# A change to a kernel

A Trainium2 kernel in Tile. Each change is traced through the code before it is run; then its result is given, and at the end why.

## The inputs

From the reference program:

~~~python
D_MODEL = 1024
BATCH = 1
SEQ = 128
DEPTH = 4
DEC_BATCH = 1
DEC_SEQ = 512
PAST_LEN = 128
GRID_W = 64
N_MIXERS = 4
N_FNET = (DEPTH + 3) // 4
N_ATTN = (DEPTH + 2) // 4
N_POOL = (DEPTH + 1) // 4
N_GMLP = DEPTH // 4
N_GROUPS = 4
GROUP_W = D_MODEL // N_GROUPS
HEAD_DIM = 128
N_Q_HEADS = D_MODEL // HEAD_DIM
N_KV_HEADS = 2
Q_PER_KV = N_Q_HEADS // N_KV_HEADS
Q_W = N_Q_HEADS * HEAD_DIM
KV_W = N_KV_HEADS * HEAD_DIM
QKV_W = Q_W + 2 * KV_W
Q_BLOCK = 128
ROPE_THETA = 10000.0
POOL_HALF = (1, 2, 4, 8)
CHUNK = 128
GMLP_W = 2 * D_MODEL
GMLP_GROUPS = 4
GMLP_GW = GMLP_W // GMLP_GROUPS
D_FF = ((8 * D_MODEL // 3 + 127) // 128) * 128
ALPHA = (2 * DEPTH) ** 0.25
BETA = (8 * DEPTH) ** -0.25
LN_EPS = 1e-6
kernel_name = "hybrid_diffusion_prefix_trunk_step"
F32 = jnp.float32
~~~

The reference program's inputs, by name, type and shape:

~~~text
x_prompt: float32 [1, 128, 1024]
x_sample: float32 [1, 512, 1024]
cache_k: float32 [1, 1, 128, 2, 128]
cache_v: float32 [1, 1, 128, 2, 128]
c: float32 [1, 1024]
c_ctx: float32 [1024]
w_mod: float32 [4, 1024, 6144]
b_mod: float32 [4, 6144]
ln_g: float32 [4, 2, 1024]
ln_b: float32 [4, 2, 1024]
ffn_w_up: float32 [4, 1024, 5632]
ffn_conv_w: float32 [4, 3, 2816]
ffn_conv_b: float32 [4, 2816]
ffn_w_down: float32 [4, 2816, 1024]
fnet_w_o: float32 [1, 1024, 1024]
attn_w_qkv: float32 [1, 1024, 1536]
attn_q_norm: float32 [1, 128]
attn_k_norm: float32 [1, 128]
attn_w_o: float32 [1, 1024, 1024]
pool_w: float32 [1, 4, 256, 256]
pool_scale: float32 [1, 1024]
gmlp_w_in: float32 [1, 1024, 4096]
gmlp_b_in: float32 [1, 4096]
gmlp_ln_g: float32 [1, 2048]
gmlp_ln_b: float32 [1, 2048]
gmlp_w_s: float32 [1, 4, 128, 128]
gmlp_b_s: float32 [1, 4, 128]
gmlp_w_o: float32 [1, 2048, 1024]
~~~

## The kernel

This version passes the check below. Parts that the changes do not touch are left out, as marked.

~~~python
import math
import types
from contextlib import ExitStack
import numpy as np
import concourse.bass as bass
import concourse.tile as tile
from concourse import mybir
F32 = mybir.dt.float32
F32R = mybir.dt.float32r
AF = mybir.ActivationFunctionType
ALU = mybir.AluOpType
AX = mybir.AxisListType
D = 1024
NK = 8
TS = 512
TP = 128
T = TS + TP
DEPTH = 4
DFF = 2816
NJ = DFF // 128
ALPHA = (2 * DEPTH) ** 0.25
EPS = 1e-6
EPS_POST = EPS / (ALPHA * ALPHA)
NQ = 8
NKV = 2
POOL_HALF = (1, 2, 4, 8)
NGRP = 4
GMW = 2 * D
HALVES = ((0, 256), (256, 640), (0, 384), (384, 640))
HW = 384
SEGS = (((0, 256, 0),), ((256, 512, 0), (512, 640, 1)), ((0, 384, 0),), ((384, 512, 0), (512, 640, 1)))
FFN_CHUNKS = {None: ((0, 7), (7, 14), (14, 22)), 3: ((0, 6), (6, 11), (11, 15), (15, 22))}
SKEW = {None: 7, 2: 6, 3: 6, 1: 6, 0: 6}
KEEP = {None: 4, (0, 0): 3, (1, 1): 5, (3, 1): 5, (1, 0): 3, (3, 0): 5}
MOD32 = (2, 0)
SPLIT = {None: 6, 3: 11, 2: 4, 1: 7}
SPLIT_POOL = {None: False, 0: 1}
SPLIT_AHEAD = {None: 2, 0: 0}
SPLIT_H = {None: 12, 2: 11, 1: 14, 3: 5, 0: 14}
KEPT = 2
SEVEN = {None: NJ, 3: 7}
HT = T // 2
BG = {None: 1, 0: 0.95}
A_SPLIT = 4
A_AHEAD = 1
LAG = 3
VPRE = ((0, 1), (0, 1), (0,), ())
V_AHEAD = 5
BAND_RANGE = ((0, 136), (120, 264), (248, 392), (376, 512), (512, 640))
BAND_KIND = (0, 1, 1, 2, 3)
LNT = 7
AHEAD = {None: (1, 2), (3, 0, 1): (3, 0), (3, 0, 0): (1, 1), (0, 1, 1): (0, 3), (0, 0, 0): (2, 3), (2, 1, 0): (2, 0), (3, 1, 3): (1, 3), (2, 0, 0): (1, 1), (2, 0, 1): (1, 3), (1, 0, 1): (2, 2), (2, 1, 1): (1, 0)}
AHEAD_L = 4
LN_A = {None: (8, 16, 16, 16, 16, 24, 24, 24, 32, 32, 40, 48, 48, 48, 48, 48, 56, 56, 56, 56), (0, 1): (4, 15, 20, 20, 26, 30, 30, 30, 33, 39, 45, 49, 49, 52, 53, 54, 61, 61, 62, 62), (2, 1): (6, 11, 16, 17, 21, 26, 26, 27, 33, 34, 48, 52, 57, 63, 63, 63, 63, 72, 76, 81), (0, 0): (0, 15, 15, 19, 22, 24, 26, 32, 37, 37, 48, 48, 58, 58, 59, 59, 60, 61, 70, 80), (1, 0): (5, 15, 17, 17, 17, 19, 21, 29, 29, 29, 44, 47, 51, 53, 53, 53, 58, 62, 73, 78), (1, 1): (10, 15, 15, 20, 20, 26, 30, 30, 33, 33, 47, 48, 60, 61, 61, 61, 61, 61, 61, 64), (3, 0): (9, 14, 17, 17, 20, 22, 22, 23, 26, 30, 43, 49, 49, 53, 53, 57, 57, 57, 60, 60), (3, 1): (8, 23, 23, 24, 24, 26, 30, 30, 30, 40, 41, 45, 55, 58, 60, 61, 67, 68, 68, 68)}
LN_B = {None: ((8, 1), (16, 9), (56, 1), (64, 9)), (0, 0): ((0, 1), (12, 9), (51, 1), (65, 9)), (2, 0): ((7, 1), (8, 9), (42, 1), (63, 9)), (1, 0): ((12, 1), (16, 9), (52, 1), (53, 9)), (0, 1): ((2, 1), (15, 9), (58, 1), (63, 9)), (2, 1): ((10, 9), (15, 1), (48, 1), (60, 9)), (3, 0): ((8, 1), (23, 9), (58, 9), (65, 1))}
LN_P = ((4, 1), (16, 1), (22, 4), (23, 3), (24, 1), (38, 2), (44, 2), (45, 1), (51, 1), (52, 3), (54, 1))
V_LNG = 0
V_LNB = V_LNG + DEPTH * 2 * NK
V_BMOD = V_LNB + DEPTH * 2 * NK
V_CW = V_BMOD + DEPTH * 48
V_CB = V_CW + DEPTH * 3 * NJ
V_PS = V_CB + DEPTH * NJ
V_BU = V_PS + NK
V_QG = V_BU + 16
V_KG = V_QG + 1
V_C = V_KG + 1
V_CC = V_C + NK
V_GG = V_CC + NK
V_GB = V_GG + 16
V_N = V_GB + 16
def at(d, key):
    return d.get(key, d[None])
def steps(g, n):
    for _ in range(n):
        next(g, None)
def finish(g):
    while True:
        try:
            next(g)
        except StopIteration as e:
            return e.value
class Kern:
    def __init__(self, ctx, tc, a):
        self.tc, self.nc, self.a = tc, tc.nc, a
        self.n = 0
        P = lambda name, bufs, **kw: ctx.enter_context(tc.tile_pool(name=name, bufs=bufs, **kw))
        self.cp = P("cp", 1)
        self.actp = P("actp", 18)
        self.hlp = P("hlp", 7)
        self.rawp = P("rawp", 4)
        self.tmpp = P("tmpp", 5)
        self.smp = P("smp", 2)
        PS = bass.MemoryType.PSUM
        self.mmp = P("mmp", 4, space=PS)
        self.bcp = P("bcp", 3, space=PS)
        self.stp = P("stp", 1, space=PS)
    def nm(self, s):
        self.n += 1
        return f"{s}{self.n}"
    def act(self, shape=(128, 2, T), dt=F32R):
        return self.actp.tile(list(shape), dt, tag="act", name=self.nm("act"))
    def tmp(self, shape, dt=F32):
        return self.tmpp.tile(list(shape), dt, tag="tmp", name=self.nm("tmp"))
    def raw(self, shape):
        return self.rawp.tile(list(shape), F32, tag="raw", name=self.nm("raw"))
    def small(self, tag, shape, bufs=2):
        return self.smp.tile(list(shape), F32, tag=tag, name=self.nm(tag), bufs=bufs)
    def mm(self, shape=(128, 512)):
        return self.mmp.tile(list(shape), F32, tag="mm", name=self.nm("mm"))
    def bc(self, shape=(128, 512)):
        return self.bcp.tile(list(shape), F32, tag="bc", name=self.nm("bc"))
    def st(self, shape):
        return self.stp.tile(list(shape), F32, tag="st", name=self.nm("st"))
    def load(self, dst, src):
        self.nc.sync.dma_start(dst, src)
    def unit(self, src, shape, e=None, dma=False):
        nc = self.nc
        r = self.raw(shape)
        self.load(r, src)
        hl = self.hlp.tile([128, 2] + list(shape[1:]), F32R, tag="hl", name=self.nm("hl"))
        self.halves(hl, r, e, dma)
        return hl
    def halves(self, hl, r, e=None, dma=False):
        nc = self.nc
        nc.scalar.copy(hl[:, 0], r)
        if dma:
            nc.scalar.activation(hl[:, 1], r, AF.Copy, scale=-1.0)
            nc.gpsimd.dma_start(hl[:, 1].bitcast(F32), r, accum_op=ALU.add)
        else:
            (e or nc.vector).tensor_sub(hl[:, 1], r, hl[:, 0])
    def split(self, dst, src, e=None):
        self.nc.scalar.copy(dst[:, 0], src)
        (e or self.nc.vector).tensor_sub(dst[:, 1], src, dst[:, 0])
    def mm3(self, out, lhs, rhs, start, stop, on=False):
        t = self.nc.tensor
        t.matmul(out, lhs[0], rhs[0], start=start, stop=False, skip_group_check=on)
        t.matmul(out, lhs[0], rhs[1], start=False, stop=False, skip_group_check=on)
        t.matmul(out, lhs[1], rhs[0], start=False, stop=stop, skip_group_check=on)
    def vec(self, col, n=1):
        return self.vecs[:, col:col + n]
    def table(self, f, x):
        self.nc.scalar.activation(self.small("tab", [128, 1]), x.bitcast(F32), f)
    def consts(self):
        nc, a = self.nc, self.a
        cp = self.cp
        self.vecs = cp.tile([128, V_N], F32, name="vecs")
# ... lines 147 to 149 left out
        self.identr = cp.tile([128, 128], F32R, name="identr")
        nc.scalar.copy(self.identr, idt)
        self.ident = self.identr[:, :].bitcast(F32)
        self.onesD = cp.tile([128, 1], F32, name="onesD")
        nc.vector.memset(self.onesD, 1.0 / D)
        self.ones = cp.tile([128, 128], F32, name="ones")
        nc.vector.memset(self.ones, 1.0)
        self.onesH = cp.tile([128, 1], F32, name="onesH")
        nc.vector.memset(self.onesH, 1.0 / 128)
        self.mhalf = cp.tile([128, 8], F32, name="mhalf")
        nc.vector.memset(self.mhalf, -0.5)
        self.x = cp.tile([128, NK, T], F32, name="x")
        self.cond = cp.tile([128, NK, 2], F32, name="cond")
        nc.scalar.activation(self.cond[:, :, 0], self.vec(V_C, NK), AF.Silu)
        nc.scalar.activation(self.cond[:, :, 1], self.vec(V_CC, NK), AF.Silu)
        self.condr = cp.tile([128, NK, 4], F32R, name="condr")
        nc.scalar.copy(self.condr[:, :, 0:2], self.cond)
        nc.vector.tensor_sub(self.condr[:, :, 2:4], self.cond, self.condr[:, :, 0:2])
        self.cbc = self.hlp.tile([128, 2, D], F32, tag="hl", name="cbc")
        nc.vector.memset(self.cbc[:, 0, 0:2], 0.0)
        self.aps = [cp.tile([128, T + 3], F32, name=f"ap{i}") for i in range(2)]
        self.bgq, self.bgf = [], 0.0
        self.mod = [cp.tile([128, 6, NK, 2], F32, name=f"mod{i}") for i in range(DEPTH)]
    def cond_rows(self):
        nc = self.nc
        for g in range(2):
            for i in range(2):
                ps = self.mm()
                for k in range(4):
                    nc.tensor.transpose(ps[:, 128 * k:128 * k + 128], self.cond[:, 4 * i + k, g:g + 1].to_broadcast([128, 128]),
                                        self.ident)
                nc.scalar.copy(self.cbc[:, g, 512 * i:512 * i + 512], ps)
    def mod_post(self, L, ft, n, ps, lo=None):
        nc = self.nc
        ch, kt = divmod(ft, NK)
        dst = self.mod[L][:, ch, kt:kt + n, :]
        nc.vector.tensor_tensor(out=dst, in0=ps, in1=self.vec(V_BMOD + 48 * L + ft, n).unsqueeze(2)
                                .to_broadcast([128, n, 2]), op=ALU.add)
        if lo is not None:
            nc.vector.tensor_add(dst, dst, lo)
        if ch in (1, 4):
            nc.vector.tensor_scalar(out=dst, in0=dst, scalar1=1.0, scalar2=None, op0=ALU.add)
        elif ch in (2, 5):
            nc.vector.tensor_scalar(out=dst, in0=dst, scalar1=1.0 / ALPHA, scalar2=None, op0=ALU.mult)
    def mod_mv(self, fb):
# ... lines 195 to 219 left out
        yield
    def mod_dve(self, L, f0, f1):
        nc = self.nc
        acc = self.small("macc", [128, 16, 2, 2], bufs=1)[:, 0:f1 - f0]
        for f in range(f0, f1):
            r = self.raw([128, D])
            self.load(r, self.a["wmod"][L - 1, f] if L else self.a["wmodg"][f - 40])
            for i in range(2):
                sl = slice(512 * i, 512 * i + 512)
                for g in range(2):
                    nc.vector.scalar_tensor_tensor(out=self.bc(), in0=r[:, sl], scalar=1.0, in1=self.cbc[:, g, sl],
                                                   op0=ALU.mult, op1=ALU.mult, accum_out=acc[:, f - f0, g, i:i + 1])
                yield
        nc.vector.tensor_add(acc[:, :, :, 0], acc[:, :, :, 0], acc[:, :, :, 1])
        for f in range(f0, f1, NK):
            self.mod_post(L, f, NK, acc[:, f - f0:f - f0 + NK, :, 0])
    def bg(self, n):
        self.bgf += n
        n = int(self.bgf)
        self.bgf -= n
        while n > 0 and self.bgq:
            try:
                next(self.bgq[0])
                n -= 1
            except StopIteration:
                self.bgq.pop(0)
    def bg_all(self):
        while self.bgq:
            self.bg(100)
    def m(self, L, ch, kt, g):
        return self.mod[L][:, ch, kt, g:g + 1]
    def sums_new(self, half):
        w = HALVES[half][1] - HALVES[half][0]
        S = types.SimpleNamespace(first=None, last=None, pool=True, nt=w // 128, n=0)
        if w <= 256:
            t = self.tmp([128, 2, w])
            S.s = (t[:, 0], t[:, 1])
        else:
            S.s = (self.tmp([128, w]), self.tmp([128, w]))
        return S
    def sums_add(self, S, z, t=None, scale=None, bias=None, pool=True):
        nc = self.nc
        src, kw = (z, {}) if t is None else (t, dict(scale=scale, bias=bias))
# ... lines 263 to 272 left out
    def sums_end(self, S):
        if S.last is not None:
            (self.nc.gpsimd if S.pool else self.nc.vector).tensor_add(S.s[1], S.s[1], S.last)
            S.last = None
# ... lines 277 to 307 left out
    def centre(self, MU, half, ahead):
        a, b = HALVES[half]
        ts = []
        for k in range(NK + ahead):
            if k < NK:
                t = self.small("lnt", [128, b - a], LNT)
                self.nc.vector.tensor_sub(t, self.x[:, k, a:b], MU)
                ts.append(t)
            if k >= ahead:
                yield k - ahead, ts[k - ahead]
    def ln1(self, t, R, L, which, half, k, S=None):
        nc = self.nc
        a, b = HALVES[half]
        z = self.x[:, k, a:b]
        scale = self.vec(V_LNG + 16 * L + 8 * which + k)
        bias = self.vec(V_LNB + 16 * L + 8 * which + k)
        nc.vector.tensor_mul(t, t, R)
        nc.scalar.activation(z, t, AF.Identity, scale=scale, bias=bias)
        if S is not None:
            self.sums_add(S, z, t, scale, bias, pool=False)
# ... lines 328 to 345 left out
    def late_steps(self, box):
        a, b = HALVES[0]
        for k in range(NK):
            self.split(box["h"][k][:, :, a:b], box["h32"][:, k, :])
            yield
    def late(self, box):
        steps(self.late_steps(box), 99)
    def evac(self, ps, L, ch, m, half, gate=None):
        nc = self.nc
        a, _ = HALVES[half]
        for s0, s1, g in SEGS[half]:
            sc = self.m(L, ch, m, g) if gate is None else gate[:, m, g:g + 1]
            nc.vector.scalar_tensor_tensor(out=self.x[:, m, s0:s1], in0=ps[:, s0 - a:s1 - a], scalar=sc,
                                           in1=self.x[:, m, s0:s1], op0=ALU.mult, op1=ALU.add)
    def project(self, gs, units, L, ch, after, fill=None, halves=(0, 1)):
# ... lines 361 to 364 left out
        for half in halves:
            S = self.sums_new(half)
# ... lines 367 to 386 left out
    def new_h(self):
        return [self.act() for _ in range(NK)]
    def up_mm(self, hs, w, half):
        a, b = HALVES[half]
        ps = self.mm([128, b - a])
        for k in range(NK):
            self.mm3(ps, (w[:, 0, k], w[:, 1, k]), (hs[k][:, 0, a:b], hs[k][:, 1, a:b]), k == 0, k == NK - 1)
        return ps
    def up_mm32(self, h32, w):
        a, b = HALVES[0]
        ps = self.mm([128, b - a])
        for k in range(NK):
            self.nc.tensor.matmul(ps, w[:, k, :], h32[:, k, :], start=k == 0, stop=k == NK - 1)
            if k < NK - 1:
                yield 1
        return ps
    def raw_unit(self, src, shape=(128, NK, 128)):
        r = self.raw(shape)
        self.load(r, src)
        return r
    def ffn_a(self, ap, ps, half):
        nc = self.nc
        if half == 0:
            nc.scalar.copy(ap[:, 1:257], ps)
        else:
            nc.scalar.copy(ap[:, 257:513], ps[:, 0:256])
            nc.scalar.copy(ap[:, 514:642], ps[:, 256:384])
    def ffn_g(self, L, j, ap, bA, bB, neg=False):
        nc = self.nc
        cw = lambda i: self.vec(V_CW + (3 * L + i) * NJ + j)
        if neg:
            c = self.tmp([128, T + 1])
            nc.scalar.activation(c, ap[:, 0:T + 1], AF.Identity, scale=cw(0), bias=self.vec(V_CB + L * NJ + j))
            for i in (1, 2):
                nc.vector.scalar_tensor_tensor(out=c, in0=ap[:, i:i + T + 1], scalar=cw(i), in1=c, op0=ALU.mult, op1=ALU.add)
            nc.scalar.activation(c, c, AF.Gelu_apprx_tanh)
            g = self.tmp([128, T])
            for x, y, ps in ((0, 0, bA), (HT, HT, bB[:, 0:512 - HT]), (512, 513, bB[:, 512 - HT:HT])):
                w = ps.shape[1]
                nc.vector.scalar_tensor_tensor(out=g[:, x:x + w], in0=ps, scalar=-1.0, in1=c[:, y:y + w],
                                               op0=ALU.mult, op1=ALU.mult)
            o = self.act()
            self.split(o, g)
            return o
        c = self.tmp([128, T])
        segs = ((slice(0, 512), 0), (slice(512, 640), 513))
        for sl, o in segs:
            n = sl.stop - sl.start
            nc.scalar.activation(c[:, sl], ap[:, o:o + n], AF.Identity, scale=cw(0), bias=self.vec(V_CB + L * NJ + j))
            for i in (1, 2):
                nc.vector.scalar_tensor_tensor(out=c[:, sl], in0=ap[:, o + i:o + i + n], scalar=cw(i), in1=c[:, sl],
                                               op0=ALU.mult, op1=ALU.add)
        nc.scalar.activation(c, c, AF.Gelu_apprx_tanh)
        g = self.tmp([128, T])
        nc.vector.tensor_mul(g[:, 0:256], c[:, 0:256], bA)
        nc.vector.tensor_mul(g[:, 256:640], c[:, 256:640], bB)
        o = self.act()
        self.split(o, g)
        return o
    def pads(self):
        for ap in self.aps:
            for c in (0, 513, 642):
                self.nc.gpsimd.memset(ap[:, c:c + 1], 0.0)
    def ffn_pre(self, L, box):
# ... lines 451 to 454 left out
        hold, late = at(SPLIT, L), self.late_steps(box)
        split, v = {}, n - hold
        for u in range(n):
            if u % 2 == 0:
                t = self.act([128, 2, 256], F32)
                box["held"].append(t)
            if u >= n - at(SPLIT_H, L):
                steps(late, 2)
            while v < min(n, u + at(SPLIT_AHEAD, L) + 1):
                if v == n - hold:
                    steps(late, 99)
                split[v] = self.unit(a["wup"][L, v], [128, NK, 128], nc.gpsimd if v % 2 and at(SPLIT_POOL, L) else None)
                v += 1
            if u < n - hold:
                ps = yield from self.up_mm32(box["h32"], self.raw_unit(a["wup"][L, u]))
            else:
                w = split.pop(u)
                ps = self.up_mm(box["h"], w, 0)
                if u >= n - KEPT:
                    box["kept"][u] = w
                yield 5
            nc.scalar.copy(t[:, u % 2], ps)
            yield 1
    def ffn(self, L, box, side, after):
# ... lines 479 to 481 left out
        def wu(i):
            return self.unit(a["wup"][L, i], [128, NK, 128])
        def skew():
            for j in range(at(SKEW, L) - 1, -1, -1):
                t = held[j]
                wa, wb = [box["kept"].pop(u) if u in box["kept"] else wu(u) for u in (2 * j, 2 * j + 1)]
                ap = self.aps[j % 2]
                self.ffn_a(ap, t[:, 0], 0)
                self.ffn_a(ap, self.up_mm(hs, wa, 1), 1)
                self.bg(at(BG, L))
                bB = self.up_mm(hs, wb, 1)
                self.bg(at(BG, L))
                gs[j] = self.ffn_g(L, j, ap, t[:, 1], bB)
        def up(j):
            wa, wb = wu(2 * j), wu(2 * j + 1)
            ap = self.aps[j % 2]
            self.ffn_a(ap, self.up_mm(hs, wa, 0), 0)
            self.bg(at(BG, L))
            self.ffn_a(ap, self.up_mm(hs, wa, 1), 1)
            self.bg(at(BG, L))
            bA = self.up_mm(hs, wb, 0)
            self.bg(at(BG, L))
            bB = self.up_mm(hs, wb, 1)
            self.bg(at(BG, L))
            gs[j] = self.ffn_g(L, j, ap, bA, bB)
        def down_unit(k0, k1):
            def f(m):
                w = self.unit(a["wdn"][L, m, :, k0:k1, :], [128, k1 - k0, 128])
                return lambda i: (w[:, 0, i], w[:, 1, i])
            return f
        def down(k0, k1, last, beside=iter(())):
            us = down_unit(k0, k1)
            g = [gs[j] for j in range(k0, k1)]
            if last:
                self.project(g, us, L, 5, after, halves=(2, 3) if L in (1, 3) else (0, 1))
                return
            for m in range(NK):
                w = us(m)
                for half in range(2):
                    x0, x1 = HALVES[half]
                    ps = self.mm([128, x1 - x0])
                    for i in range(k1 - k0):
                        self.mm3(ps, w(i), (g[i][:, 0, x0:x1], g[i][:, 1, x0:x1]), i == 0, i == k1 - k0 - 1)
                    self.evac(ps, L, 5, m, half)
                    self.bg(at(BG, L))
                steps(beside, 1)
        def seven_pre():
            acts = [self.act([128, 2, 2, HT]) for _ in range(3)]
            n1, n2, t3 = [], [], []
            v = nc.vector
            fl = lambda x: x.bitcast(F32)
            A, B = slice(0, HT), slice(HT, T)
            for k in range(4):
                if k < 2:
                    room = [acts[k][:, 0], acts[k][:, 1], acts[2][:, k]]
                else:
                    t = self.hlp.tile([128, 3, 2, HT], F32R, tag="hl", name=self.nm("op"))
                    room = [t[:, i] for i in range(3)]
                up, lo = fl(hs[k][:, :, :]), fl(hs[k + 4][:, :, :])
                w, z = self.tmp([128, 2, HT]), self.tmp([128, 2, HT])
                v.tensor_sub(w, up[:, :, A], up[:, :, B])
                v.tensor_add(w[:, 0], w[:, 0], w[:, 1])
                self.split(room[0], w[:, 0])
                v.tensor_sub(z, lo[:, :, B], up[:, :, B])
                v.tensor_add(z[:, 0], z[:, 0], z[:, 1])
                self.split(room[1], z[:, 0])
                yield
                v.scalar_tensor_tensor(out=z[:, 0], in0=z[:, 0], scalar=-1.0, in1=up[:, 0, A], op0=ALU.mult, op1=ALU.subtract)
                v.tensor_sub(z[:, 0], z[:, 0], up[:, 1, A])
                self.split(room[2], z[:, 0])
                v.scalar_tensor_tensor(out=z[:, 0], in0=z[:, 0], scalar=-1.0, in1=lo[:, 0, A], op0=ALU.mult, op1=ALU.subtract)
                v.tensor_sub(z[:, 0], z[:, 0], lo[:, 1, A])
                self.split(hs[k][:, :, B], z[:, 0])
                for o, r in zip((n1, t3, n2), room):
                    o.append(r)
                yield
            b = lambda k, sl: (hs[k][:, 0, sl], hs[k][:, 1, sl])
            pair = lambda t: (t[:, 0], t[:, 1])
            yield ([b(k, slice(0, HT)) for k in range(4)], [b(k + 4, slice(0, HT)) for k in range(4)],
                   [pair(t) for t in n2], [pair(t) for t in n1], [pair(t) for t in t3],
                   [b(k + 4, slice(HT, T)) for k in range(4)], [b(k, slice(HT, T)) for k in range(4)])
        def up7(j, ops):
            v = nc.vector
            ra, rb = self.raw_unit(a["wup"][L, 2 * j]), self.raw_unit(a["wup"][L, 2 * j + 1])
            new = lambda n=8: self.hlp.tile([128, 2, n, 128], F32R, tag="hl", name=self.nm("hl"))
            a1, a2, b1, b2 = ra[:, 0:4], ra[:, 4:8], rb[:, 0:4], rb[:, 4:8]
            S = self.hlp.tile([128, 16, 128], F32, tag="hl", name=self.nm("sums"))
            v.tensor_add(S[:, 4:8], b1, b2)
            v.tensor_add(S[:, 0:4], a1, b1)
            v.tensor_add(S[:, 8:12], a1, S[:, 4:8])
            v.tensor_add(S[:, 12:16], a2, S[:, 8:12])
            wA, wB, wC, wD = new(), new(), new(), new(4)
            self.halves(wA, ra, dma=True)
            self.halves(wB, S[:, 8:16])
            self.halves(wC, S[:, 0:8])
            self.halves(wD, b2)
            X, Y, Z = self.mm([128, HT]), self.mm([128, HT]), self.bc([128, HT])
            def prod(ps, w, k0, rhs, first):
                for k in range(4):
                    self.mm3(ps, (w[:, 0, k0 + k], w[:, 1, k0 + k]), rhs[k], first and k == 0, k == 3, not first)
            def keep(ps):
                t = self.small("lnt", [128, HT], LNT)
                nc.scalar.copy(t, ps)
                return t
            ap = self.aps[j % 2]
            prod(X, wA, 0, ops[0], True)
            r1 = keep(X)
            prod(Y, wA, 4, ops[1], True)
            v.tensor_add(ap[:, 1:1 + HT], r1, Y)
            self.bg(at(BG, L))
            prod(X, wB, 0, ops[2], False)
            r2 = keep(X)
            prod(Z, wC, 4, ops[3], True)
            m5 = keep(Z)
            self.bg(at(BG, L))
            prod(X, wC, 0, ops[4], False)
            v.tensor_add(m5, m5, X)
            prod(Z, wB, 4, ops[5], False)
            v.tensor_add(ap[:, 1 + HT:513], r2[:, 0:512 - HT], Z[:, 0:512 - HT])
            v.tensor_add(ap[:, 514:642], r2[:, 512 - HT:HT], Z[:, 512 - HT:HT])
            self.bg(at(BG, L))
            prod(X, wD, 0, ops[6], False)
            self.bg(at(BG, L))
            gs[j] = self.ffn_g(L, j, ap, X, m5, neg=True)
        if L == 0:
            self.bgq.append(self.mod_dve(0, 40, 48))
        ops = None
        pend = None
        for ci, (k0, k1) in enumerate(at(FFN_CHUNKS, L)):
            if ci == 0:
                skew()
            for j in range(max(k0, at(SKEW, L)), k1):
                if j >= at(SEVEN, L):
                    up7(j, ops)
                else:
                    up(j)
                side(j)
                if pend is not None and j == k0:
                    pre7 = seven_pre() if j + 1 == at(SEVEN, L) else iter(())
                    down(*pend, False, pre7)
                    ops = next(pre7, ops)
                    pend = None
            pend = (k0, k1)
        self.bg_all()
        down(*pend, True)
    def boundary(self, L, which, box, pre=None):
        def ln(half, S):
# ... lines 629 to 632 left out
            MU, R = next(st)
            yield
            if L == DEPTH - 1 and which == 1:
                a, b = HALVES[half]
                for k, t in self.centre(MU, half, AHEAD_L):
# ... lines 638 to 642 left out
            if half in (0, 2):
                if which == 1 and nL == 2:
                    box["hf"] = [self.act([128, 2, T], F32) for _ in range(NK // 2)]
                else:
                    box["h"] = self.new_h()
                    box["h32"] = self.hlp.tile([128, NK, 256], F32, tag="hl", name=self.nm("h32"))
            S = self.sums_new(half)
# ... lines 650 to 655 left out
            MU, R = next(st)
# ... lines 657 to 660 left out
        def after(half, S):
            g = ln(half, S)
            if half in (0, 2):
                return g
            sched = list(LN_P if half == 3 else at(LN_B, (L, which)))
            n = 0
            for i, w in enumerate(pre(box) if pre is not None else ()):
                n += w
                while sched and sched[0][0] <= n:
                    steps(g, sched.pop(0)[1])
            steps(g, 99)
        return after
    def fnet(self, after):
        nc, a = self.nc, self.a
        def mods(*fbs):
            for fb in fbs:
                yield from self.mod_mv(fb)
# ... lines 678 to 699 left out
        F = [self.unit(a["dft_t"][:, 2 * i:2 * i + 2, :], [128, 2, 512]) for i in range(2)]
# ... lines 701 to 725 left out
        def feat(g):
            Ag = A.pop(g)
            for lt in range(2):
                ls = slice(128 * lt, 128 * lt + 128)
                out = self.tmp([128, T])
                P, Q = self.mm(), self.mm()
# ... lines 732 to 754 left out
        CS = self.unit(a["dft_c"], [128, 2, 2, 256])
# ... lines 756 to 770 left out
        def us(m):
            w = self.unit(a["wfo"][m], [128, NK, 128])
            return lambda i: (w[:, 0, i], w[:, 1, i])
        self.project(o, us, 0, 2, after, lambda: steps(m69, 2))
    def attention_pre(self, box):
        nc, a = self.nc, self.a
        kq = [self.act([128, 2, T], F32) for _ in range((NKV + NQ) // 2)]
        msq = self.smp.tile([128, NKV + NQ, 5], F32, tag="msq", name="msq", bufs=1)
        inv = self.smp.tile([128, NKV + NQ, 5], F32, tag="rq", name="rq", bufs=1)
# ... lines 780 to 782 left out
        def flush():
            while pend:
                i, x0, x1, sq = pend.pop(0)
                n = (x1 - x0) // 128
                st = self.mm([128, 3])
                for t in range(n):
                    nc.tensor.matmul(st[:, t:t + 1], sq[:, 128 * t:128 * t + 128], self.onesH, start=True, stop=True)
                nc.vector.tensor_scalar(out=msq[:, i, x0 // 128:x1 // 128], in0=st[:, 0:n], scalar1=EPS, scalar2=None,
                                        op0=ALU.add)
        def head(i, half, ps):
            x0, x1 = HALVES[half]
            flush()
            sq = self.tmp([128, HW])[:, 0:x1 - x0]
            nc.scalar.activation(sq, ps, AF.Square)
            nc.scalar.activation(dst(i)[:, x0:x1], ps, AF.Identity, scale=self.vec(V_KG if i < NKV else V_QG))
            pend.append((i, x0, x1, sq))
        V = self.hlp.tile([128, 2, 4, 256], F32R, tag="hl", name="V")
        kp, vp = self.aps[0][:, 0:256].rearrange("p (a b) -> p a b", a=2), self.aps[0][:, 256:512]
        def vals(t, ps):
            if t < 4:
                self.split(V[:, :, t, :], ps)
            else:
                nc.scalar.copy(vp, ps)
                self.load(a["new_v"], vp)
# ... lines 807 to 834 left out
    def attention(self, box, after):
# ... lines 836 to 840 left out
        ninv = self.smp.tile([128, NQ, 5], F32, tag="ninv", name="ninv", bufs=1)
# ... lines 842 to 847 left out
        Vc = self.rawp.tile([128, 2, 256], F32R, tag="raw", name="Vc")
        self.split(Vc, cr[:, 1])
        K = []
        def rope(x):
            t = self.tmp([128, TS])
            for p in (0, 32, 64, 96):
                q = p ^ 32
                self.load(t[p:p + 32, :], x[q:q + 32, 0:TS])
            nc.vector.tensor_mul(t, t, sin)
            nc.gpsimd.tensor_mul(x[:, 0:TS], x[:, 0:TS], cos)
            nc.vector.tensor_add(x[:, 0:TS], x[:, 0:TS], t)
        def finish(i):
            nc.gpsimd.tensor_tensor(out=inv[:, i, :], in0=msq[:, i, :], in1=self.mhalf[:, 0:5], op=ALU.pow)
            x = dst(i)
            if i < NKV:
                R = [self.mm(), self.mm([128, 128])]
# ... lines 864 to 885 left out
        def vtile(t):
            ps = self.mm([128, 256])
            for k in range(NK):
                sl = slice(128 * t, 128 * t + 128)
                self.mm3(ps, (hs[k][:, 0, sl], hs[k][:, 1, sl]), (wv[k // 4][:, 0, k % 4], wv[k // 4][:, 1, k % 4]),
                         k == 0, k == NK - 1)
            flush()
            vals(t, ps)
# ... lines 894 to 929 left out
        def inv_sums(h, i):
            k = 256 * ((2 * h + i) % 2)
            return self.aps[1][:, k:k + 256]
# ... lines 933 to 970 left out
        def q_split(h):
            oh = self.act()
            self.split(oh[:, :, 0:TS], dst(NKV + h)[:, 0:TS])
            o.append(oh)
# ... lines 975 to 991 left out
        def us(m):
            w = self.unit(a["wao"][m], [128, NK, 128])
            return lambda i: (w[:, 0, i], w[:, 1, i])
        self.table(AF.Gelu_apprx_tanh, o[NQ - 1][:, 1, T - 1:T])
        self.project(o, us, 1, 2, after)
    def pool_pre(self, box):
# ... lines 998 to 1000 left out
        gate = self.smp.tile([128, NK, 2], F32, tag="pgate", name="pgate", bufs=1)
# ... lines 1002 to 1009 left out
        def hw(ts):
            for i in range(2):
                for t in ts:
                    ps = self.mm()
                    for gi in range(2):
                        for kt in range(2):
                            nc.tensor.matmul(ps[:, 256 * gi:256 * gi + 256], box["hf"][2 * i + gi][:, kt, 128 * t:128 * t + 128],
                                             w[i][:, gi, kt, :], start=(gi == 0 and kt == 0), stop=(gi == 1 and kt == 1))
                    nc.scalar.copy(u[t][:, 512 * i:512 * i + 512], ps)
                    yield 4
        def mix(half):
            x0, x1 = HALVES[half]
            S = self.sums_new(half)
            for m in range(NK):
                ps = self.mm([128, x1 - x0])
                nc.tensor.matmul(ps, zero[:, 0:128], zero[:, 0:x1 - x0], start=True, stop=False)
                for t in range(5):
                    lo, hi = BAND_RANGE[t]
# ... lines 1028 to 1040 left out
        S = yield from mix(0)
        for _ in self.after[2, 0](0, S):
            yield 2
    def pool(self, box, after):
        hw, mix = box["pool"]
        finish(hw((3, 4)))
        after(1, finish(mix(1)))
    def gmlp_pre(self, box):
# ... lines 1049 to 1052 left out
        def vt(f, t):
            return v0[f][:, t, :] if f < 2 else v[f // 2][:, t, 128 * (f % 2):128 * (f % 2) + 128]
        stats = self.tmp([128, 5, 9, 6])
        def v_post(fb, t, ps, bias):
            z = self.tmp([128, 512])
            nc.vector.tensor_add(z, ps, bias)
            for f, i, n in (((0, 0, 1), (1, 1, 1), (2, 2, 2)) if fb == 0 else ((4 * fb, 0, 2), (4 * fb + 2, 2, 2))):
                d = vt(f, t) if n == 1 else v[f // 2][:, t, :]
                nc.scalar.activation(d, z[:, 128 * i:128 * i + 128 * n], AF.Gelu_apprx_tanh)
                nc.vector.bn_stats(stats[:, t, (f + 2) // 2 if f > 1 else f, :], d)
        def v_bias(fb):
            bias = self.tmp([128, 512])
            self.load(bias, a["gbc"][:, fb])
            return bias
        last = max(fb for fb in range(4) if VPRE[fb])
        late, kept = self.late_steps(box), []
        for fb, ts in enumerate(VPRE):
# ... lines 1070 to 1072 left out
            for i in range(4):
                split = fb == last
                if fb == last - 1:
                    steps(late, 2)
                while len(kept) < min(4, 4 * (fb - last) + i + 1 + V_AHEAD):
                    kept.append(self.unit(a["wgv"][last, len(kept)], [128, 2, 512]))
                w = kept[i] if split else self.raw_unit(a["wgv"][fb, i], [128, 2, 512])
                for k in (2 * i, 2 * i + 1):
                    for t in ts:
                        sl = slice(128 * t, 128 * t + 128)
                        if split:
                            h = box["h"][k]
                            self.mm3(ps[t], (h[:, 0, sl], h[:, 1, sl]), (w[:, 0, k % 2], w[:, 1, k % 2]), k == 0, k == NK - 1)
# ... lines 1086 to 1093 left out
        box["v"] = vt, v, stats, v_post, v_bias
    def gmlp(self, box, after):
        nc, a = self.nc, self.a
        hs = box["h"]
        vt, v, stats, v_post, v_bias = box["v"]
        last, kept = box["kept"]
        for fb in sorted(range(4), key=lambda i: i != last):
            w = kept if fb == last else [self.unit(a["wgv"][fb, i], [128, 2, 512]) for i in range(4)]
            bias = v_bias(fb)
            for t in range(len(VPRE[fb]), 5):
                sl = slice(128 * t, 128 * t + 128)
                ps = self.mm()
                for k in range(NK):
                    self.mm3(ps, (hs[k][:, 0, sl], hs[k][:, 1, sl]), (w[k // 2][:, 0, k % 2], w[k // 2][:, 1, k % 2]),
                             k == 0, k == NK - 1)
                v_post(fb, t, ps, bias)
        mv = self.smp.tile([128, 5, 2], F32, tag="vmv", name="vmv", bufs=1)
        rv = self.smp.tile([128, 5], F32, tag="vrv", name="vrv", bufs=1)
        for t in range(5):
            nc.vector.bn_aggr(mv[:, t, :], stats[:, t])
        nc.vector.tensor_scalar(out=rv, in0=mv[:, :, 1], scalar1=EPS, scalar2=None, op0=ALU.add)
        rv2 = self.smp.tile([128, 5], F32, tag="vrv2", name="vrv2", bufs=1)
        nc.gpsimd.tensor_tensor(out=rv2, in0=rv, in1=self.mhalf[:, 0:5], op=ALU.pow)
# ... lines 1117 to 1120 left out
        ps = self.mm([128, 4, 128])
        nc.tensor.matmul(ps, self.ones, wsT, start=True, stop=True)
        wsum = self.tmp([128, 4, 128])
        nc.scalar.copy(wsum, ps)
        gs = []
        def chain(k0, k1, last):
            g = gs[k0:k1]
            def us2():
                box = {}
                def us(m):
                    if k1 - k0 == 8:
                        w = self.unit(a["wgo"][m // 2, :, m % 2, k0:k1, :], [128, 8, 128])
                        return lambda i: (w[:, 0, i], w[:, 1, i])
                    if m % 2 == 0 or m // 2 not in box:
                        box[m // 2] = self.unit(a["wgo"][m // 2, :, :, k0:k1, :], [128, 2, k1 - k0, 128])
                    w = box[m // 2]
                    return lambda i: (w[:, 0, m % 2, i], w[:, 1, m % 2, i])
                return us
            us = us2()
            if last:
                self.project(g, us, 3, 2, after)
                return
            for m in range(NK):
                w = us(m)
                for half in range(2):
                    x0, x1 = HALVES[half]
                    ps = self.mm([128, x1 - x0])
                    for i in range(k1 - k0):
                        self.mm3(ps, w(i), (g[i][:, 0, x0:x1], g[i][:, 1, x0:x1]), i == 0, i == k1 - k0 - 1)
                    self.evac(ps, 3, 2, m, half)
        early = [self.hlp.tile([128, 2, T], F32R, tag="hl", name=self.nm("g")) for _ in range(3)]
        for t in early:
            nc.scalar.copy(t[:, 0, 0:2], self.identr[:, 0:2])
        bounds = {4: (0, 4), 8: (4, 8), 16: (8, 16)}
        for f in range(16):
            gr = f // 4
            xf = self.tmp([128, 5, 128])
            for t in range(5):
                nc.vector.tensor_scalar(out=xf[:, t, :], in0=vt(f, t), scalar1=mv[:, t, 0:1], scalar2=rv2[:, t:t + 1],
                                        op0=ALU.subtract, op1=ALU.mult)
            wu = self.unit(a["wgu"][f], [128, NK, 128])
            u = self.tmp([128, T])
            for half in range(2):
                x0, x1 = HALVES[half]
                ps = self.up_mm(hs, wu, half)
                nc.scalar.activation(u[:, x0:x1], ps, AF.Gelu_apprx_tanh, bias=self.vec(V_BU + f))
            s1, s2 = self.mm([128, 4, 128]), self.mm([128, 1, 128])
            for t in range(5):
                dst = s1[:, t, :] if t < 4 else s2[:, 0, :]
                nc.tensor.matmul(dst, xf[:, t, :], wsT[:, gr, :], start=True, stop=True)
            c = self.small("lnt", [128, 1, 128], LNT)
            nc.vector.scalar_tensor_tensor(out=c, in0=wsum[:, gr:gr + 1, :], scalar=self.vec(V_GB + f), in1=bsb[:, gr:gr + 1, :],
                                           op0=ALU.mult, op1=ALU.add)
            g32 = self.tmp([128, 5, 128])
            for d, ps, n in ((g32[:, 0:4, :], s1, 4), (g32[:, 4:5, :], s2, 1)):
                nc.vector.scalar_tensor_tensor(out=d, in0=ps, scalar=self.vec(V_GG + f), in1=c.to_broadcast([128, n, 128]),
                                               op0=ALU.mult, op1=ALU.add)
            gf = g32.rearrange("p a b -> p (a b)")
            nc.vector.tensor_mul(gf, gf, u)
            hl = early[f - 1] if 1 <= f < 4 else self.act()
            self.split(hl, gf)
            gs.append(hl)
            if f + 1 in bounds:
                chain(*bounds[f + 1], f == 15)
    def build(self):
        self.consts()
        boxes = {(L, w): {} for L in range(DEPTH) for w in range(2)}
        pre = {(L, 0): lambda b, L=L: self.ffn_pre(L, b) for L in range(DEPTH)}
        pre.update({(0, 1): self.attention_pre, (1, 1): self.pool_pre, (2, 1): self.gmlp_pre})
        self.after = {k: self.boundary(*k, boxes[k], pre.get(k)) for k in boxes}
        for L in range(DEPTH):
            if L == 0:
                self.fnet(self.after[L, 0])
            else:
                [None, self.attention, self.pool, self.gmlp][L](boxes[L - 1, 1], self.after[L, 0])
            def side(j, nxt=L + 1, L=L):
                if j == 7 and nxt < DEPTH:
                    self.bgq += [self.mod_dve(nxt, 16 * i, 16 * i + 16) for i in range(3)]
            self.ffn(L, boxes[L, 0], side, self.after[L, 1])
def _c(a):
    return np.ascontiguousarray(a)
def _fm(a):
    a = a.reshape(a.shape[:-1] + (a.shape[-1] // 128, 128))
    return np.moveaxis(a, -1, 0)
# ... lines 1205 to 1207 left out
    def dft_seq(n):
        k = np.arange(n)
        ang = 2 * np.pi * (np.outer(k, k) % n) / n
        c, s = np.cos(ang) / np.sqrt(n), np.sin(ang) / np.sqrt(n)
        return np.concatenate([c[:, :n // 2 + 1], s[:, 1:n // 2]], 1)
# ... lines 1213 to 1241 left out
def _layout(i):
# ... lines 1243 to 1255 left out
    def wtiles(w):
        kk, mm = w.shape
        return w.reshape(kk // 128, 128, mm // 128, 128).transpose(2, 1, 0, 3)
    up = np.stack([wtiles(w) for w in i["ffn_w_up"]])
    f["wup"] = np.stack([up[:, :NJ], up[:, NJ:]], 2).reshape(DEPTH, 2 * NJ, 128, NK, 128)
    f["wdn"] = np.stack([wtiles(w) for w in i["ffn_w_down"]])
    f["wfo"] = wtiles(i["fnet_w_o"][0])
# ... lines 1263 to 1278 left out
_OUTS = {"y": (128, NK, T), "new_k": (2, 128, 128), "new_v": (128, 256)}
def kernel(**inputs):
# ... lines 1281 to 1286 left out
    for n, v in ins.items():
        arrays[f"in_{n}"] = v
        aps[n] = nc.dram_tensor(f"in_{n}", v.shape, F32, kind="ExternalInput").ap()
    for n, s in _OUTS.items():
        aps[n] = nc.dram_tensor(f"out_{n}", s, F32, kind="ExternalOutput").ap()
# ... lines 1292 to 1299 left out
~~~

## The check

Each version is built for the chip and then run in the instruction-level simulator with its race detector on. The run must end, and the outputs must be finite and agree with the reference within bounds. A version can fail by a data race, a semaphore race, a deadlock, NaN or inf, wrong values, a read of memory that it has not written, or a refusal by the build. The simulator fills memory that was never written with NaN and refuses most reads of bytes that still belong to an earlier tile. Tile gives a tile its slot at its first write; tiles of one tag take their slots in the order in which the code first writes them, while other ready work may be reordered; a deadlock over slots is found when the kernel is built.

## Change 1, to the kernel above

~~~diff
--- before.py
+++ after.py
@@ -29,7 +29,7 @@
 HALVES = ((0, 256), (256, 640), (0, 384), (384, 640))
 HW = 384
 SEGS = (((0, 256, 0),), ((256, 512, 0), (512, 640, 1)), ((0, 384, 0),), ((384, 512, 0), (512, 640, 1)))
-FFN_CHUNKS = {None: ((0, 7), (7, 14), (14, 22)), 3: ((0, 6), (6, 11), (11, 15), (15, 22))}
+FFN_CHUNKS = {None: ((0, 7), (7, 14), (14, 22)), 2: ((0, 6), (6, 11), (11, 15), (15, 22)), 3: ((0, 6), (6, 11), (11, 15), (15, 22))}
 SKEW = {None: 7, 2: 6, 3: 6, 1: 6, 0: 6}
 KEEP = {None: 4, (0, 0): 3, (1, 1): 5, (3, 1): 5, (1, 0): 3, (3, 0): 5}
 MOD32 = (2, 0)
@@ -38,9 +38,10 @@
 SPLIT_AHEAD = {None: 2, 0: 0}
 SPLIT_H = {None: 12, 2: 11, 1: 14, 3: 5, 0: 14}
 KEPT = 2
-SEVEN = {None: NJ, 3: 7}
+SEVEN = {None: NJ, 2: 7, 3: 7}
 HT = T // 2
 BG = {None: 1, 0: 0.95}
+BG_SEVEN, BG_DOWN, BG_GMLP = 0.36, 0.42, 1.5
 A_SPLIT = 4
 A_AHEAD = 1
 LAG = 3
@@ -523,32 +524,40 @@
                     for i in range(k1 - k0):
                         self.mm3(ps, w(i), (g[i][:, 0, x0:x1], g[i][:, 1, x0:x1]), i == 0, i == k1 - k0 - 1)
                     self.evac(ps, L, 5, m, half)
-                    self.bg(at(BG, L))
+                    self.bg(at(BG, L) if at(SEVEN, L) == NJ else BG_DOWN)
                 steps(beside, 1)
         def seven_pre():
             acts = [self.act([128, 2, 2, HT]) for _ in range(3)]
+            hl = self.hlp.tile([128, 3, 2, HT], F32R, tag="hl", name=self.nm("op"))
             n1, n2, t3 = [], [], []
             v = nc.vector
             fl = lambda x: x.bitcast(F32)
             A, B = slice(0, HT), slice(HT, T)
+            def pair(d, x):
+                nc.scalar.copy(d[0], x)
+                v.tensor_sub(d[1], x, d[0])
             for k in range(4):
                 if k < 2:
-                    room = [acts[k][:, 0], acts[k][:, 1], acts[2][:, k]]
+                    room = [(t[:, 0], t[:, 1]) for t in (acts[k][:, 0], acts[k][:, 1], acts[2][:, k])]
+                elif k == 2:
+                    room = [(hl[:, i, 0], hl[:, i, 1]) for i in range(3)]
                 else:
-                    t = self.hlp.tile([128, 3, 2, HT], F32R, tag="hl", name=self.nm("op"))
-                    room = [t[:, i] for i in range(3)]
+                    room = [tuple(self.smp.tile([128, HT], F32R, tag="lnt", name=self.nm("op"), bufs=LNT) for _ in range(2))
+                            for _ in range(2)]
+                    t = self.tmp([128, 2, HT], F32R)
+                    room.append((t[:, 0], t[:, 1]))
                 up, lo = fl(hs[k][:, :, :]), fl(hs[k + 4][:, :, :])
                 w, z = self.tmp([128, 2, HT]), self.tmp([128, 2, HT])
                 v.tensor_sub(w, up[:, :, A], up[:, :, B])
                 v.tensor_add(w[:, 0], w[:, 0], w[:, 1])
-                self.split(room[0], w[:, 0])
+                pair(room[0], w[:, 0])
                 v.tensor_sub(z, lo[:, :, B], up[:, :, B])
                 v.tensor_add(z[:, 0], z[:, 0], z[:, 1])
-                self.split(room[1], z[:, 0])
+                pair(room[1], z[:, 0])
                 yield
                 v.scalar_tensor_tensor(out=z[:, 0], in0=z[:, 0], scalar=-1.0, in1=up[:, 0, A], op0=ALU.mult, op1=ALU.subtract)
                 v.tensor_sub(z[:, 0], z[:, 0], up[:, 1, A])
-                self.split(room[2], z[:, 0])
+                pair(room[2], z[:, 0])
                 v.scalar_tensor_tensor(out=z[:, 0], in0=z[:, 0], scalar=-1.0, in1=lo[:, 0, A], op0=ALU.mult, op1=ALU.subtract)
                 v.tensor_sub(z[:, 0], z[:, 0], lo[:, 1, A])
                 self.split(hs[k][:, :, B], z[:, 0])
@@ -556,9 +565,8 @@
                     o.append(r)
                 yield
             b = lambda k, sl: (hs[k][:, 0, sl], hs[k][:, 1, sl])
-            pair = lambda t: (t[:, 0], t[:, 1])
             yield ([b(k, slice(0, HT)) for k in range(4)], [b(k + 4, slice(0, HT)) for k in range(4)],
-                   [pair(t) for t in n2], [pair(t) for t in n1], [pair(t) for t in t3],
+                   n2, n1, t3,
                    [b(k + 4, slice(HT, T)) for k in range(4)], [b(k, slice(HT, T)) for k in range(4)])
         def up7(j, ops):
             v = nc.vector
@@ -574,7 +582,7 @@
             self.halves(wA, ra, dma=True)
             self.halves(wB, S[:, 8:16])
             self.halves(wC, S[:, 0:8])
-            self.halves(wD, b2)
+            self.halves(wD, b2, dma=True)
             X, Y, Z = self.mm([128, HT]), self.mm([128, HT]), self.bc([128, HT])
             def prod(ps, w, k0, rhs, first):
                 for k in range(4):
@@ -588,20 +596,20 @@
             r1 = keep(X)
             prod(Y, wA, 4, ops[1], True)
             v.tensor_add(ap[:, 1:1 + HT], r1, Y)
-            self.bg(at(BG, L))
+            self.bg(BG_SEVEN)
             prod(X, wB, 0, ops[2], False)
             r2 = keep(X)
             prod(Z, wC, 4, ops[3], True)
             m5 = keep(Z)
-            self.bg(at(BG, L))
+            self.bg(BG_SEVEN)
             prod(X, wC, 0, ops[4], False)
             v.tensor_add(m5, m5, X)
             prod(Z, wB, 4, ops[5], False)
             v.tensor_add(ap[:, 1 + HT:513], r2[:, 0:512 - HT], Z[:, 0:512 - HT])
             v.tensor_add(ap[:, 514:642], r2[:, 512 - HT:HT], Z[:, 512 - HT:HT])
-            self.bg(at(BG, L))
+            self.bg(BG_SEVEN)
             prod(X, wD, 0, ops[6], False)
-            self.bg(at(BG, L))
+            self.bg(BG_SEVEN)
             gs[j] = self.ffn_g(L, j, ap, X, m5, neg=True)
         if L == 0:
             self.bgq.append(self.mod_dve(0, 40, 48))
@@ -1097,6 +1105,7 @@
         hs = box["h"]
         vt, v, stats, v_post, v_bias = box["v"]
         last, kept = box["kept"]
+        self.bgq += [self.mod_dve(3, 8 * i, 8 * i + 8) for i in (2, 3, 4)]
         for fb in sorted(range(4), key=lambda i: i != last):
             w = kept if fb == last else [self.unit(a["wgv"][fb, i], [128, 2, 512]) for i in range(4)]
             bias = v_bias(fb)
@@ -1107,6 +1116,7 @@
                     self.mm3(ps, (hs[k][:, 0, sl], hs[k][:, 1, sl]), (w[k // 2][:, 0, k % 2], w[k // 2][:, 1, k % 2]),
                              k == 0, k == NK - 1)
                 v_post(fb, t, ps, bias)
+                self.bg(BG_GMLP)
         mv = self.smp.tile([128, 5, 2], F32, tag="vmv", name="vmv", bufs=1)
         rv = self.smp.tile([128, 5], F32, tag="vrv", name="vrv", bufs=1)
         for t in range(5):
@@ -1164,6 +1174,7 @@
                 x0, x1 = HALVES[half]
                 ps = self.up_mm(hs, wu, half)
                 nc.scalar.activation(u[:, x0:x1], ps, AF.Gelu_apprx_tanh, bias=self.vec(V_BU + f))
+                self.bg(BG_GMLP / 2)
             s1, s2 = self.mm([128, 4, 128]), self.mm([128, 1, 128])
             for t in range(5):
                 dst = s1[:, t, :] if t < 4 else s2[:, 0, :]
@@ -1180,6 +1191,8 @@
             hl = early[f - 1] if 1 <= f < 4 else self.act()
             self.split(hl, gf)
             gs.append(hl)
+            if f == 15:
+                self.bg_all()
             if f + 1 in bounds:
                 chain(*bounds[f + 1], f == 15)
     def build(self):
@@ -1195,7 +1208,9 @@
                 [None, self.attention, self.pool, self.gmlp][L](boxes[L - 1, 1], self.after[L, 0])
             def side(j, nxt=L + 1, L=L):
                 if j == 7 and nxt < DEPTH:
-                    self.bgq += [self.mod_dve(nxt, 16 * i, 16 * i + 16) for i in range(3)]
+                    self.bgq += [self.mod_dve(nxt, 16 * i, 16 * i + 16) for i in range(3 if nxt < 3 else 1)]
+                elif j == 7:
+                    self.bgq.append(self.mod_dve(L, 40, 48))
             self.ffn(L, boxes[L, 0], side, self.after[L, 1])
 def _c(a):
     return np.ascontiguousarray(a)
~~~

### Trace

1. The hunks, in order.
 - `FFN_CHUNKS`: layer 2 gets (0,6),(6,11),(11,15),(15,22), as layer 3 has. This sets the trips of `down`.
 - `SEVEN` gains `2: 7`, so layer 2 runs `up7` for j = 7..21. Three constants, `BG_SEVEN, BG_DOWN, BG_GMLP`, are new.
 - `down`: the background rate is `BG_DOWN` where SEVEN is active.
 - `seven_pre`: one "hl" operand tile instead of two. The k = 3 operands move to four "lnt" tiles and one "tmp" tile. A local `pair` replaces `self.split` for the rooms.
 - `up7`: `halves(wD, b2, dma=True)`; its `bg` calls use `BG_SEVEN`.
 - `gmlp`: queues `mod_dve(3, 16..24)`, `(24..32)` and `(32..40)`, adds `bg` calls, and adds a `bg_all` at f == 15.
 - `side`: layer 2 queues only `mod_dve(3, 0, 16)`. Layer 3 queues `mod_dve(3, 40, 48)` at j == 7.

2. Layer 2 loop. Skew gives gs[0..5]. At ci = 1, `range(max(6, 6), 11)` starts at j = 6: `up(6)`, `side(6)`, then `pend == (0,6)` and j == k0. `j + 1 == 7`, so `pre7 = seven_pre()`. `down` steps it once for each of 8 m. The generator yields twice for each of 4 k, which is 8. `next(pre7, ops)` then takes the ninth yield, the operand lists. `up7(7, ops)` follows with real operands.

3. "act" slots, 18. At down(0,6): 8 hs, gs 0..6 (7) and 3 `acts`, total 18. At the last chunk: 8 + 3 + 7 (15..21) = 18. Both fit exactly; a gs tile asks for a slot only when `split` first writes it.

4. "lnt" slots, 7. Four operands are held from k = 3 until `up7(21)`. `keep` makes r1, r2 and m5 per j, total 7. Can r1 of j+1 starve? r1 of j is last read by `v.tensor_add(ap[:, 1:1 + HT], r1, Y)`, r2 by the two `ap` adds, and m5 by `ffn_g`. Each read is issued before its successor's first write, so the three slots rotate. The held operands' last readers precede the closing `down`, in which `centre` needs "lnt" again.

5. "tmp" slots, 5. At k = 3 there are w, z and the operand t; afterwards t plus c and g of `ffn_g`, so 3. `down` without `last` takes none. A row of 2*320 floats is 640, below the 641 of c. No shortage.

6. "hl" slots, 7. `cbc` is an "hl" tile that lives until the last `mod_dve` reads it, so it now stays live in the seven phases of layers 2 and 3. Count: cbc 1, `op` 1, and S, wA, wB, wC, wD 5, total 7. That fits, with S of j+1 able to reuse S of j once wB and wC are made. In `gmlp` the printed holders include cbc plus 4 kept units, later cbc plus 3 `early`. Lines 1049 to 1052 and 1117 to 1120 are left out and are not counted.

7. `wD` by DMA. `b2 = rb[:, 4:8]` is [128,4,128] and `hl[:, 1]` of `new(4)` has the same shape. ACT writes the negated rounded value, then an accumulating DMA adds r. The Trainium skill's DMA page allows accumulation only on the gpsimd path, and `nc.gpsimd.dma_start` is that path. The same page warns against another access to bytes under accumulation. The only other accesses are the earlier ACT write and the later matmul reads, and Tile orders both around the DMA.

8. Operands of `pair`. `nc.scalar.copy(d[0], x)` and `v.tensor_sub(d[1], x, d[0])` are the two lines of `split`, with the halves passed separately. The lists n1, t3 and n2 now hold tuples, and `mm3` indexes `rhs[k][0]` and `[1]`. The `zip((n1, t3, n2), room)` order is kept.

9. Modulation of layer 3: who writes each chapter, and before which read? `mod_post` sets `ch = ft // 8`. In the old code layer 2 queued f 0..48, all six chapters, and `bg_all` drained them. The new writers are:
 - ch 0, 1: `mod_dve(3, 0, 16)`, queued in layer 2 at j = 7 and drained by `bg_all` before the last `down`. The boundary after it may read them.
 - ch 2: f 16..24, queued at the start of `gmlp`. It needs 17 `next` calls. The `v_post` calls number 3 + 3 + 4 + 5 = 15, and 15 * 1.5 gives 22 steps. It is finished before `chain(0, 4)` reads `evac(ps, 3, 2, ...)`.
 - ch 3, 4: f 24..40, drained at the latest by `bg_all` at f == 15, ahead of the closing chain and its boundary.
 - ch 5: f 40..48, queued only by `elif j == 7: self.bgq.append(self.mod_dve(L, 40, 48))` with L = 3.

10. First read of ch 5 in layer 3. `at(FFN_CHUNKS, 3)` starts (0,6),(6,11) and SKEW is 6. At ci = 0, `range(max(0, 6), 6)` is empty, so `skew()` runs alone and `side` is not called. At ci = 1, j = 6: `up(6)`; `side(6)`, where neither branch matches; then `j == k0` runs `down(0, 6, False, pre7)`. For m = 0, half 0 it calls `self.evac(ps, L, 5, m, half)`, which reads `sc = self.m(L, ch, m, g)`, that is `mod[3][:, 5, 0, 0:1]`. `side(7)` comes one j later, after all 16 evacuations have been written.

11. Could another printed line fill it first? Layer 0 has its own `mod_dve(0, 40, 48)` at the top of `ffn`, guarded by `if L == 0`. `mod_mv` is called from `fnet`, layer 0's mixer. `self.mod` is made in `consts` by `cp.tile` with no memset. The `gate` argument of `evac` is not passed by `down`. Nothing printed writes mod[3] ch 5 before that read.

12. Effect. Dependencies follow the code order, so the read has no producer to wait for; the later `mod_dve` becomes a write after the read. It is not a race and not a deadlock. mod[3] is a tile of the constant pool, already holding its slot from ch 0 to 4, and its ch 5 bytes belong to no earlier tile, so no stale-tile refusal applies. They hold the fill, NaN. `scalar_tensor_tensor` multiplies PSUM by NaN and adds to `self.x`, so x becomes NaN for every m and both halves, and the final layer norm carries it to y.

13. Weighing. Slot counts in layers 2 and 3 close at their limits and the new operands are legal. The ch 5 read before its write is certain on every schedule, because it is fixed by code order. The forecast is failure by NaN arising in `evac` of layer 3's first down chunk; a report naming it as a read of unwritten memory is the near alternative.

Verdict before the run: it produces NaN or inf (chance of passing: 4 in 100).

### Result

The version read memory that it had not written, or went out of bounds.

~~~text
RuntimeError: Attempt to read data for sbuf tensor mod3_110 (id: 22) accessed memory that's uninitialized
~~~

## Trying a fix

Steps 9 to 12 found this fault: mod3_110 is `mod[3]`, read unwritten at chapter 5 by `evac` in `down(0, 6)` before `side(7)` queues f 40..48. A repair must finish that writer earlier; the `gmlp` queue is chosen, since its `bg_all` drains it whatever the rates.

~~~diff
--- before.py
+++ after.py
@@ -1106,5 +1106,5 @@
         vt, v, stats, v_post, v_bias = box["v"]
         last, kept = box["kept"]
-        self.bgq += [self.mod_dve(3, 8 * i, 8 * i + 8) for i in (2, 3, 4)]
+        self.bgq += [self.mod_dve(3, 8 * i, 8 * i + 8) for i in (2, 3, 4, 5)]
         for fb in sorted(range(4), key=lambda i: i != last):
             w = kept if fb == last else [self.unit(a["wgv"][fb, i], [128, 2, 512]) for i in range(4)]
@@ -1210,6 +1210,4 @@
                 if j == 7 and nxt < DEPTH:
                     self.bgq += [self.mod_dve(nxt, 16 * i, 16 * i + 16) for i in range(3 if nxt < 3 else 1)]
-                elif j == 7:
-                    self.bgq.append(self.mod_dve(L, 40, 48))
             self.ffn(L, boxes[L, 0], side, self.after[L, 1])
 def _c(a):
~~~

Chapter 5 becomes the fourth generator, 17 steps behind the 51 of chapters 2 to 4, so chapter 2 is still ready before `chain(0, 4)`. About 46 steps run at the `bg` calls and `bg_all` drains the rest before layer 3's `ffn`. One `macc` slot suffices, as the generators run in turn, and `cbc` ends sooner, which eases "hl". Left-out lines and the accuracy of seven products in layer 2 remain the risk. Chance of passing: 87 in 100.

The patched version passed the check.

The patched version passed, so the unwritten read is gone; no chip ran it. The patch cures the fault and no longer queues chapter 5 inside layer 3's `ffn`. Queueing it at the top of `ffn` and draining it before the first `down` would also put the write before the read; that was not run. The forecast's "17 steps behind the 51" is false: `bg` lowers `n` only on a yield, 16 per generator, hence 16 behind 48. No run tested a hunk alone.

## Why change 1 failed

The deciding rule is Tile's: dependencies follow written order, so a read with no earlier write has nothing to wait for. The run confirms that the check refuses such a read. The message names no instruction; the code order points to `evac`.

In the kernel before the change, layer 2's `side(7)` queued all 48 features of layer 3, and `bg_all` drained them before layer 2's last `down`.

A chip would be harmed too: by the code, the down product added to `self.x` would be scaled by whatever those bytes held (not run).

The trace in hindsight. The forecast was right as to cause, which steps 9 and 10 decided. Its form of failure was off. Step 12 is false in "x becomes NaN for every m and both halves": the simulator stopped at the read of `mod3`, so no NaN reached x. Step 13's "failure by NaN arising in `evac`" was off for the same reason, though it named the unwritten read as the near alternative. Recounted and right: 18 act slots, 7 lnt, 7 hl, 15 `v_post` calls, 17 `next` calls. Step 6 left some lines uncounted; step 11 rested on printed lines only, and the message agrees. The patched version keeps the `seven_pre` and `up7` edits and the `gmlp` edits with one more generator. Its pass leaves no slot doubts for layer 2 and for `gmlp`; in layer 3's seven phase `cbc` is no longer live.

To carry over. When background work that fills a table is moved to a later queue point, find the first reader of each chapter in the unrolled loop order and check that the queueing and draining come before it. Here a hook at j == 7 came one trip after the chunk that reads at j == 6.
